# Start-up of the kernel: how the first layer's pre-norm gain reaches the normalized activations, with the warm-up matmuls and issue ordering around it

A Trainium2 kernel in Tile, reviewed for correctness before it was run.

## The reference

~~~python
import jax, jax.numpy as jnp
from jax import lax
import numpy as np
D_MODEL = 1024
BATCH = 1
SEQ = 256
DEPTH = 2
POOL_GROUPS = 4
POOL_WINDOWS = (2, 4, 8, 16)
POOL_WIDTH = 3 * D_MODEL // 8
POOL_GROUP_DIM = POOL_WIDTH // POOL_GROUPS
CONV_WIDTH = 3 * D_MODEL // 8
HEAD_DIM = 64
DIL_CONFIGS = ((128, 1), (512, 4), (2048, 16))
HEADS_PER_GROUP = 4
ATTN_HEADS = HEADS_PER_GROUP * len(DIL_CONFIGS)
ATTN_WIDTH = ATTN_HEADS * HEAD_DIM
ATTN_OUT_WIDTH = HEADS_PER_GROUP * HEAD_DIM
ROT_DIM = HEAD_DIM // 4
ROPE_THETA = 500000.0
QUERY_BLOCK = 128
N_BRANCHES = 3
IN_SPLITS = (POOL_WIDTH, CONV_WIDTH, CONV_WIDTH, CONV_WIDTH, ATTN_WIDTH, ATTN_WIDTH, ATTN_WIDTH, N_BRANCHES * D_MODEL)
IN_WIDTH = POOL_WIDTH + 3 * CONV_WIDTH + 3 * ATTN_WIDTH + N_BRANCHES * D_MODEL
MEM_LEN = 256
MEM_HEADS = 4
MEM_HEAD_DIM = D_MODEL // 8
MEM_WIDTH = MEM_HEADS * MEM_HEAD_DIM
D_FF = ((8 * D_MODEL // 3 + 127) // 128) * 128
CONV_K = 3
RMS_EPS = 1e-6
kernel_name = "hybrid_gated_pool_conv_dilattn_block"
def rmsnorm(x, g):
    xf = x.astype(jnp.float32)
    y = xf * lax.rsqrt(jnp.mean(xf * xf, axis=-1, keepdims=True) + RMS_EPS)
    return (y * g.astype(jnp.float32)).astype(x.dtype)
def split_cols(u, sizes):
    outs, start = [], 0
    for s in sizes:
        outs.append(u[..., start:start + s])
        start += s
    return outs
def causal_dwconv(u, w):
    k, c = w.shape
    return lax.conv_general_dilated(
        u, w[:, None, :].astype(u.dtype), window_strides=(1,), padding=((k - 1, 0),),
        dimension_numbers=("NWC", "WIO", "NWC"), feature_group_count=c)
def rope_tables(positions):
    inv = ROPE_THETA ** (-jnp.arange(0, ROT_DIM, 2, dtype=jnp.float32) / ROT_DIM)
    ang = positions.astype(jnp.float32)[..., None] * inv
    return jnp.cos(ang)[:, :, None, :], jnp.sin(ang)[:, :, None, :]
def apply_partial_rope(u, cos, sin):
    half = ROT_DIM // 2
    uf = u[..., :ROT_DIM].astype(jnp.float32)
    u1, u2 = uf[..., :half], uf[..., half:]
    rot = jnp.concatenate([u1 * cos - u2 * sin, u2 * cos + u1 * sin], axis=-1).astype(u.dtype)
    return jnp.concatenate([rot, u[..., ROT_DIM:]], axis=-1)
def multiscale_pool(u, pool_w, pool_scale):
    b, s, _ = u.shape
    ug = u.reshape(b, s, POOL_GROUPS, POOL_GROUP_DIM).astype(jnp.float32)
    cs = jnp.cumsum(ug, axis=1)
    t = jnp.arange(s)
    outs = []
    for g, w in enumerate(POOL_WINDOWS):
        c = cs[:, :, g]
        prev = jnp.pad(c, ((0, 0), (w, 0), (0, 0)))[:, :s]
        cnt = jnp.minimum(t + 1, w).astype(jnp.float32)[None, :, None]
        outs.append((c - prev) / cnt - ug[:, :, g])
    pooled = jnp.stack(outs, axis=2)
    mixed = jnp.einsum("bsgc,gcd->bsgd", pooled, pool_w.astype(jnp.float32))
    return (mixed.reshape(b, s, POOL_WIDTH) * pool_scale.astype(jnp.float32)).astype(u.dtype)
def dilated_attention(q, k, v):
    b, s, _, hd = q.shape
    ng = len(DIL_CONFIGS)
    def grp(u):
        return u.reshape(b, s, ng, HEADS_PER_GROUP, hd).transpose(2, 0, 3, 1, 4)
    qg, kg, vg = grp(q), grp(k), grp(v)
    scale = hd ** -0.5
    def block(bi):
        start = bi * QUERY_BLOCK
        t = start + jnp.arange(QUERY_BLOCK)
        qb = lax.dynamic_slice_in_dim(qg, start, QUERY_BLOCK, axis=3)
        outs, lses = [], []
        for g, (window, dil) in enumerate(DIL_CONFIGS):
            offs = jnp.arange(window // dil + 1) * dil
            idx = t[:, None] - offs[None, :]
            valid = idx >= 0
            idx = jnp.maximum(idx, 0)
            kk = jnp.take(kg[g], idx, axis=2)
            vv = jnp.take(vg[g], idx, axis=2)
            sc = jnp.einsum("bhqd,bhqkd->bhqk", qb[g], kk).astype(jnp.float32) * scale
            sc = jnp.where(valid, sc, -jnp.inf)
            m = jnp.max(sc, axis=-1, keepdims=True)
            p = jnp.exp(sc - m)
            den = jnp.sum(p, axis=-1, keepdims=True)
            o = jnp.einsum("bhqk,bhqkd->bhqd", p, vv.astype(jnp.float32)) / den
            outs.append(o)
            lses.append(m + jnp.log(den))
        wts = jax.nn.softmax(jnp.stack(lses, axis=0), axis=0)
        return jnp.sum(wts * jnp.stack(outs, axis=0), axis=0).astype(q.dtype)
    out = lax.map(block, jnp.arange(s // QUERY_BLOCK))
    return out.transpose(1, 0, 3, 2, 4).reshape(b, s, ATTN_OUT_WIDTH)
def memory_cross_attention(h, mem_n, w_q, w_kv, w_o):
    b, s, _ = h.shape
    q = (h @ w_q).reshape(b, s, MEM_HEADS, MEM_HEAD_DIM)
    kv = mem_n @ w_kv
    k = kv[..., :MEM_WIDTH].reshape(b, -1, MEM_HEADS, MEM_HEAD_DIM)
    v = kv[..., MEM_WIDTH:].reshape(b, -1, MEM_HEADS, MEM_HEAD_DIM)
    sc = jnp.einsum("bshd,bmhd->bhsm", q, k).astype(jnp.float32) * (MEM_HEAD_DIM ** -0.5)
    p = jax.nn.softmax(sc, axis=-1)
    o = jnp.einsum("bhsm,bmhd->bshd", p, v.astype(jnp.float32)).astype(h.dtype)
    return o.reshape(b, s, MEM_WIDTH) @ w_o
def setup_inputs(seed: int = 0) -> dict:
    key = jax.random.key(seed)
    ks = jax.random.split(key, 32)
    f32 = jnp.float32
    def nrm(k, shape, fan_in):
        return jax.random.normal(k, shape, f32) * (fan_in ** -0.5)
    def gain(k, n):
        return 1.0 + 0.05 * jax.random.normal(k, (DEPTH, n), f32)
    return {
        "x": jax.random.normal(ks[0], (BATCH, SEQ, D_MODEL), f32),
        "mem": jax.random.normal(ks[1], (BATCH, MEM_LEN, D_MODEL), f32),
        "positions": jnp.broadcast_to(jnp.arange(SEQ, dtype=jnp.int32), (BATCH, SEQ)),
        "norm_mix_pre": gain(ks[2], D_MODEL),
        "norm_mix_post": gain(ks[3], D_MODEL),
        "w_in": nrm(ks[4], (DEPTH, D_MODEL, IN_WIDTH), D_MODEL),
        "pool_w": nrm(ks[5], (DEPTH, POOL_GROUPS, POOL_GROUP_DIM, POOL_GROUP_DIM), POOL_GROUP_DIM),
        "pool_scale": 1.0 + 0.1 * jax.random.normal(ks[6], (DEPTH, POOL_WIDTH), f32),
        "conv_b_w": nrm(ks[7], (DEPTH, CONV_K, CONV_WIDTH), CONV_K),
        "w_branch_a": nrm(ks[8], (DEPTH, POOL_WIDTH, D_MODEL), POOL_WIDTH),
        "w_branch_b": nrm(ks[9], (DEPTH, CONV_WIDTH, D_MODEL), CONV_WIDTH),
        "w_branch_c": nrm(ks[10], (DEPTH, ATTN_OUT_WIDTH, D_MODEL), ATTN_OUT_WIDTH),
        "w_out": nrm(ks[11], (DEPTH, D_MODEL, D_MODEL), D_MODEL),
        "norm_mem_pre": gain(ks[12], D_MODEL),
        "norm_mem_post": gain(ks[13], D_MODEL),
        "norm_memkv": gain(ks[14], D_MODEL),
        "w_mq": nrm(ks[15], (DEPTH, D_MODEL, MEM_WIDTH), D_MODEL),
        "w_mkv": nrm(ks[16], (DEPTH, D_MODEL, 2 * MEM_WIDTH), D_MODEL),
        "w_mo": nrm(ks[17], (DEPTH, MEM_WIDTH, D_MODEL), MEM_WIDTH),
        "norm_ffn_pre": gain(ks[18], D_MODEL),
        "norm_ffn_post": gain(ks[19], D_MODEL),
        "w_up": nrm(ks[20], (DEPTH, D_MODEL, 2 * D_FF), D_MODEL),
        "conv_ffn_w": nrm(ks[21], (DEPTH, CONV_K, D_FF), CONV_K),
        "w_down": nrm(ks[22], (DEPTH, D_FF, D_MODEL), D_FF),
    }
def reference(x, mem, positions, norm_mix_pre, norm_mix_post, w_in, pool_w, pool_scale, conv_b_w,
              w_branch_a, w_branch_b, w_branch_c, w_out, norm_mem_pre, norm_mem_post, norm_memkv,
              w_mq, w_mkv, w_mo, norm_ffn_pre, norm_ffn_post, w_up, conv_ffn_w, w_down):
    b, s, d = x.shape
    cos, sin = rope_tables(positions)
    cos, sin = cos.astype(x.dtype), sin.astype(x.dtype)
    for l in range(DEPTH):
        h = rmsnorm(x, norm_mix_pre[l])
        a_in, b_x, b_b, b_c, q, k, v, gate_in = split_cols(h @ w_in[l], IN_SPLITS)
        br_a = multiscale_pool(a_in, pool_w[l], pool_scale[l]) @ w_branch_a[l]
        br_b = (b_b * causal_dwconv(b_c * b_x, conv_b_w[l])) @ w_branch_b[l]
        q = apply_partial_rope(q.reshape(b, s, ATTN_HEADS, HEAD_DIM), cos, sin)
        k = apply_partial_rope(k.reshape(b, s, ATTN_HEADS, HEAD_DIM), cos, sin)
        v = v.reshape(b, s, ATTN_HEADS, HEAD_DIM)
        br_c = dilated_attention(q, k, v) @ w_branch_c[l]
        gates = jax.nn.sigmoid(gate_in.astype(jnp.float32)).astype(x.dtype).reshape(b, s, N_BRANCHES, d)
        merged = gates[:, :, 0] * br_a + gates[:, :, 1] * br_b + gates[:, :, 2] * br_c
        x = x + rmsnorm(merged @ w_out[l], norm_mix_post[l])
        h = rmsnorm(x, norm_mem_pre[l])
        mem_n = rmsnorm(mem, norm_memkv[l])
        x = x + rmsnorm(memory_cross_attention(h, mem_n, w_mq[l], w_mkv[l], w_mo[l]), norm_mem_post[l])
        h = rmsnorm(x, norm_ffn_pre[l])
        u = h @ w_up[l]
        ua, ub = u[..., :D_FF], u[..., D_FF:]
        y = (jax.nn.silu(causal_dwconv(ua, conv_ffn_w[l])) * ub) @ w_down[l]
        x = x + rmsnorm(y, norm_ffn_post[l])
    return x
_drawn_inputs = setup_inputs
def setup_inputs(seed=0):
    import zlib
    import numpy as np
    out = dict(_drawn_inputs(seed))
    spreads = {}
    factors = {}
    for name, (base, spread) in spreads.items():
        noise = np.random.default_rng([zlib.crc32(name.encode()), seed]).standard_normal(out[name].shape)
        drawn = base * np.exp(spread * noise) if base else spread * noise
        out[name] = __import__('jax').numpy.asarray(drawn.astype(out[name].dtype))
    for name, factor in factors.items():
        out[name] = (out[name] * factor).astype(out[name].dtype)
    return out
~~~

## The kernel before

This version passed the check below.

~~~python
import math
from contextlib import ExitStack
import numpy as np
import concourse.bass as bass
import concourse.tile as tile
from concourse import mybir
from concourse._compat import with_exitstack
F32 = mybir.dt.float32
F32R = mybir.dt.float32r
I32 = mybir.dt.int32
AF = mybir.ActivationFunctionType
ALU = mybir.AluOpType
AX = mybir.AxisListType
P = 128
RAW = 5
WB = 7
K1 = 6
K2 = 4
PIECES = 2
TAIL = 6
AT_OUT = 5
AT_V = 4
AT_V0 = 2
AT_MO = 3
AT_UP = 5
RUN_IN = (2, 4)
FIRST = (2, 5)
DURING = (1, 4, 3, 0)
D = 1024
S = 256
DEPTH = 2
KC = D // P
POOL_W = 384
CONV_W = 384
ATT_W = 768
WINDOWS = (2, 4, 8, 16)
GROUP = POOL_W // len(WINDOWS)
DILS = ((128, 1), (512, 4), (2048, 16))
HG = 4
HD = 64
ROT = 16
THETA = 500000.0
MH = 4
MD = 128
FF = 2816
NF = FF // P
EPS = 1e-6
MASKED = -3.0e38
COL_Q = POOL_W + 3 * CONV_W
COL_K = COL_Q + ATT_W
COL_V = COL_K + ATT_W
COL_G = COL_V + ATT_W
C_ID = 0
C_MASK = C_ID + P
C_WINV = C_MASK + 5 * P
C_TOP = C_WINV + 3
C_RC = C_TOP + 3
C_INV = C_RC + 48
C_N = C_INV + 1
V_KV = 0
V_PS = V_KV + KC
V_CB = V_PS + 3
V_CF = V_CB + 9
V_N = V_CF + 3 * NF
TWO_PI = 2.0 * math.pi
MAGIC = 12582912.0
def _pieces(value, first_bit, width, n):
    out, rest, bit = [], value, first_bit
    for _ in range(n):
        unit = 2.0 ** (bit - width + 1)
        piece = math.floor(rest / unit) * unit
        out.append(piece)
        rest -= piece
        bit -= width
    return out
def _constants():
    c = np.zeros((P, C_N), np.float32)
    c[:, C_ID:C_ID + P] = np.eye(P)
    own = [2 * np.arange(P) + half for half in range(2)]
    blocks = ((0, 0, 1), (0, 0, 0), (1, 0, 0), (2, 0, 0), (0, 1, 0))
    for n, (g, qh, kh) in enumerate(blocks):
        window, dil = DILS[g]
        off = own[qh][:, None] - own[kh][None, :]
        ok = (off >= 0) & (off % dil == 0) & (off <= (window // dil) * dil)
        c[:, C_MASK + n * P:C_MASK + (n + 1) * P] = np.where(ok, 0.0, MASKED)
    for ch in range(3):
        feat = ch * P + np.arange(P)
        w = np.array(WINDOWS)[feat // GROUP]
        c[:, C_WINV + ch] = 1.0 / w
        c[:, C_TOP + ch] = (w == w.max())
        c[:, C_RC + 16 * ch:C_RC + 16 * (ch + 1)] = 1.0 / np.minimum(np.arange(16)[None, :] + 1, w[:, None])
    half = ROT // 2
    inv = (np.float32(THETA) ** (-np.arange(0, ROT, 2, dtype=np.float32) / np.float32(ROT))).astype(np.float32)
    for base in (0, HD):
        c[base:base + half, C_INV] = -inv
        c[base + half:base + ROT, C_INV] = inv
    return c
@with_exitstack
def kernel_body(
    ctx: ExitStack,
    tc: tile.TileContext,
    cst: bass.AP,
    x: bass.AP,
    mem: bass.AP,
    positions: bass.AP,
    norm_mix_pre: bass.AP,
    norm_mix_post: bass.AP,
    w_in: bass.AP,
    pool_w: bass.AP,
    pool_scale: bass.AP,
    conv_b_w: bass.AP,
    w_branch_a: bass.AP,
    w_branch_b: bass.AP,
    w_branch_c: bass.AP,
    w_out: bass.AP,
    norm_mem_pre: bass.AP,
    norm_mem_post: bass.AP,
    norm_memkv: bass.AP,
    w_mq: bass.AP,
    w_mkv: bass.AP,
    w_mo: bass.AP,
    norm_ffn_pre: bass.AP,
    norm_ffn_post: bass.AP,
    w_up: bass.AP,
    conv_ffn_w: bass.AP,
    w_down: bass.AP,
    out: bass.AP,
):
    nc = tc.nc
    te, ve, se, gp = nc.tensor, nc.vector, nc.scalar, nc.gpsimd
    pool = ctx.enter_context(tc.tile_pool(name="sb", bufs=1))
    psum = ctx.enter_context(tc.tile_pool(name="ps", bufs=4, space=bass.MemoryType.PSUM))
    def mm_bank():
        return psum.tile([P, 512], F32, tag="mm", name="mm", bufs=4)
    def at_bank():
        return psum.tile([P, 512], F32, tag="at", name="at", bufs=2)
    def tr_bank():
        return psum.tile([P, 512], F32, tag="tr", name="tr", bufs=2)
    def small(cols=1):
        return pool.tile([P, cols], F32, tag="small", name="small", bufs=16)
    BESIDE = 64
    def placed(shape, dt, tag, name, off, cols, bufs=1, cols_more=64):
        n = math.prod(shape[1:])
        v = pool.tile([P, cols + cols_more], dt, tag=tag, name=name, bufs=bufs)[:, off // 4:off // 4 + n]
        if len(shape) == 3:
            return v.rearrange("p (a b) -> p a b", a=shape[1])
        if len(shape) == 4:
            return v.rearrange("p (a b c) -> p a b c", a=shape[1], b=shape[2])
        return v
    def slot(shape, dt=F32, name="big", off=0):
        return placed(shape, dt, "big", name, off, D, 8)
    def k1(shape=(P, S), dt=F32, name="k1"):
        return pool.tile(list(shape), dt, tag="k1", name=name, bufs=K1)
    def k2(shape=(P, 2, S), dt=F32, name="k2"):
        return pool.tile(list(shape), dt, tag="k2", name=name, bufs=K2)
    def half_of(ap, t):
        if len(ap.shape) == 2:
            return ap.rearrange("p (i r) -> p i r", r=2)[:, :, t]
        return ap.rearrange("p k (i r) -> p k i r", r=2)[:, :, :, t]
    def split(hi, lo, src):
        return (se.copy(out=hi, in_=src),
                ve.tensor_tensor(out=lo, in0=src, in1=hi.bitcast(F32), op=ALU.subtract))
    pool.tile([P, D], F32, tag="raw", name="raw", bufs=RAW)
    pool.tile([P, BESIDE // 4], F32, tag="gap", name="gap")
    for part in ("whi", "wlo"):
        pool.tile([P, D], F32R, tag=part, name=part, bufs=WB)
    for l in range(DEPTH):
        pool.tile([P, V_N], F32, tag=f"cols{l}", name=f"cols{l}")
    split_ends, squares = [], []
    def unit(ap, shape):
        raw = pool.tile(shape, F32, tag="raw", name="raw", bufs=RAW)
        nc.sync.dma_start(out=raw, in_=ap)
        hi = pool.tile(shape, F32R, tag="whi", name="whi", bufs=WB)
        lo = pool.tile(shape, F32R, tag="wlo", name="wlo", bufs=WB)
        flat = "p k c -> p (k c)" if len(shape) == 3 else "p c -> p c"
        rv, hv, lv = [a.rearrange(flat) for a in (raw, hi, lo)]
        for n in range(PIECES):
            c = slice(n * D // PIECES, (n + 1) * D // PIECES)
            split_ends.append(split(hv[:, c], lv[:, c], rv[:, c]))
        return hi, lo
    def unit_cols(w, c0, half):
        return unit(
            w[half * 512:(half + 1) * 512, c0:c0 + 256].rearrange("(kc p) c -> p kc c", p=P),
            [P, 4, 256])
    def unit_row(w, kc):
        return unit(w[kc * P:(kc + 1) * P, :], [P, D])
    def product_t(w, c0, act, between=None):
        ps = mm_bank()
        for half in range(2):
            hi, lo = unit_cols(w, c0, half)
            if half == 1 and between is not None:
                between()
            for b in range(2):
                cs = slice(b * P, (b + 1) * P)
                for kc in range(4):
                    k = half * 4 + kc
                    ah, al = act(k)
                    o = ps[:, b * S:(b + 1) * S]
                    first = half == 0 and b == 0 and kc == 0
                    last = half == 1 and b == 1 and kc == 3
                    te.matmul(o, lhsT=hi[:, kc, cs], rhs=ah, start=first, stop=False)
                    te.matmul(o, lhsT=hi[:, kc, cs], rhs=al, start=False, stop=False)
                    te.matmul(o, lhsT=lo[:, kc, cs], rhs=ah, start=False, stop=last)
        return ps
    def chunk_a(banks, wu, ah, al, first, last):
        hi, lo = wu
        order = [(n, ps) for n in range(2) for ps in range(3)]
        if not last:
            order.sort(key=lambda e: e[1] == 2)
        for n, ps in order:
            cs = slice(n * 512, (n + 1) * 512)
            te.matmul(banks[n], lhsT=al if ps == 2 else ah, rhs=(lo if ps == 1 else hi)[:, cs],
                      start=first and ps == 0, stop=last and ps == 2)
    def product_a(w, nk, act, on_tile, tail, before):
        units = [None] * nk
        banks = ([mm_bank(), mm_bank()], [mm_bank(), mm_bank()])
        cut = max(0, nk - tail)
        def go(k, t):
            ah, al = act(k)
            chunk_a(banks[t], units[k], half_of(ah, t), half_of(al, t), k == 0, k == nk - 1)
        for k in range(nk):
            units[k] = unit_row(w, k)
            go(k, 0)
            if k < cut:
                go(k, 1)
        finish = on_tile(0, banks[0])
        for k in range(cut, nk):
            if k == min(cut + before, nk - 1):
                finish()
            go(k, 1)
        return on_tile(1, banks[1])
    x_sb = [pool.tile([P, D], F32, tag=f"x{t}", name=f"x{t}") for t in range(2)]
    cs_sb = pool.tile([P, C_N], F32, tag="cst", name="cst_sb")
    halves = [slice(0, 512), slice(512, 1024)]
    def load_x(t):
        for c in halves:
            nc.sync.dma_start(out=x_sb[t][:, c], in_=x[0, :, c].rearrange("(i r) d -> r i d", r=2)[t])
    ident = cs_sb[:, C_ID:C_ID + P]
    mask = cs_sb[:, C_MASK:C_MASK + 5 * P]
    half_c = pool.tile([P, 1], F32, tag="halfc", name="half_c")
    ve.memset(half_c, -0.5)
    warm = small()
    se.activation(warm, half_c, AF.Square)
    def gain(vec):
        g = pool.tile([P, D], F32, tag="gain", name="gain", bufs=2)
        for c in halves:
            nc.sync.dma_start(out=g[:, c], in_=vec[c].partition_broadcast(P))
        return g
    def rstd_of(ms, extra=None):
        r = small()
        if extra is None:
            ve.tensor_scalar(out=r, in0=ms, scalar1=EPS, scalar2=None, op0=ALU.add)
        else:
            ve.tensor_scalar(out=r, in0=ms, scalar1=extra, scalar2=EPS, op0=ALU.add, op1=ALU.add)
        q = small()
        gp.tensor_tensor(out=q, in0=r, in1=half_c, op=ALU.pow)
        return q
    def mean_square(parts, junk):
        ms = small(2)
        for n in range(2):
            squares.append(se.activation(junk[:, halves[n]], parts[n], AF.Square, scale=1.0 / 32.0,
                                         accum_out=ms[:, n:n + 1]))
        return rstd_of(ms[:, 0:1], ms[:, 1:2])
    scaled = []
    def pre_norm(t, g, dst, junk=None):
        if not isinstance(g, list):
            g = [g[:, c] for c in halves]
        xg = pool.tile([P, D], F32, tag="nb", name="xg", bufs=2)
        if junk is None:
            junk = pool.tile([P, D], F32, tag="na", name="junk", bufs=2)
        for n in range(2):
            scaled.append(ve.tensor_tensor(out=xg[:, halves[n]], in0=x_sb[t][:, halves[n]], in1=g[n], op=ALU.mult))
        r = mean_square([x_sb[t][:, c] for c in halves], junk)
        hi, lo = dst
        for n in range(2):
            scaled.append(ve.tensor_scalar(out=xg[:, halves[n]], in0=xg[:, halves[n]], scalar1=r, scalar2=None,
                                           op0=ALU.mult))
        def finish():
            for n in range(2):
                ps = tr_bank()
                for i in range(4):
                    k = n * 4 + i
                    te.transpose(ps[:, i * P:(i + 1) * P], xg[:, k * P:(k + 1) * P], ident)
                pv = ps.rearrange("p (k t) -> p k t", k=4)
                ends = split(half_of(hi[:, n * 4:n * 4 + 4, :], t), half_of(lo[:, n * 4:n * 4 + 4, :], t), pv)
            return ends
        return finish
    def post_norm(t, banks, g, parts=halves):
        og = pool.tile([P, D], F32, tag="na", name="og", bufs=2)
        junk = pool.tile([P, D], F32, tag="nb", name="junk2", bufs=2)
        r = mean_square(banks, junk)
        for n in range(2):
            ve.tensor_tensor(out=og[:, halves[n]], in0=banks[n], in1=g[:, halves[n]], op=ALU.mult)
        for c in parts:
            ve.scalar_tensor_tensor(out=x_sb[t][:, c], in0=og[:, c], scalar=r, in1=x_sb[t][:, c],
                                    op0=ALU.mult, op1=ALU.add)
        return og
    def boundary(t, banks, g_post, g_pre, dst):
        og = post_norm(t, banks, g_post)
        return pre_norm(t, g_pre, dst, og)
    def new_h():
        hi = pool.tile([P, KC, S], F32R, tag="hhi", name="hhi")
        lo = pool.tile([P, KC, S], F32R, tag="hlo", name="hlo")
        return hi, lo
    def value_unit(l, n):
        return unit_cols(w_in[l], COL_V + 256 * (n // 2), n % 2)
    row = pool.tile([P, D], F32, tag="gain", name="row", bufs=2)
    ones = pool.tile([P, D], F32, tag="gain", name="ones", bufs=2)
    ve.memset(ones[:, 0:S], 1.0)
    nc.scalar.dma_start(out=row[0:1, :], in_=norm_mix_pre[0:1, :])
    load_x(0)
    def run_in(n):
        idle = tr_bank()
        for _ in range(n):
            te.matmul(idle[:, 0:S], lhsT=ones[:, 0:P], rhs=ones[:, 0:S], start=True, stop=True)
    run_in(RUN_IN[0])
    spread = [at_bank(), at_bank()]
    for n in range(2):
        te.matmul(spread[n], lhsT=ones[0:1, 0:P], rhs=row[0:1, halves[n]], start=True, stop=True)
    run_in(RUN_IN[1])
    h = new_h()
    finish = pre_norm(0, spread, h)
    with tc.issue_after(scaled[-1].ins):
        v_units = [value_unit(0, 0)]
    nc.sync.dma_start(out=cs_sb[:, 0:P], in_=cst[:, 0:P])
    ends = finish()
    with tc.issue_after(ends[0].ins), tc.issue_after(ends[1].ins):
        v_units += [value_unit(0, 1)]
    load_x(1)
    with tc.issue_after(split_ends[-1][0].ins), tc.issue_after(split_ends[-1][1].ins):
        finish = pre_norm(1, spread, h)
    with tc.issue_after(squares[-1].ins), tc.issue_after(scaled[-3].ins):
        v_units += [value_unit(0, 2)]
    with tc.issue_after(scaled[-1].ins):
        v_units += [value_unit(0, 3)]
    cols = []
    def feature_columns():
        for l in range(DEPTH):
            rows = pool.tile([V_N, P], F32, tag="rows", name="rows")
            for src, r0, n in (
                (norm_memkv[l].rearrange("(r p) -> r p", p=P), V_KV, KC),
                (pool_scale[l].rearrange("(r p) -> r p", p=P), V_PS, 3),
                (conv_b_w[l].rearrange("k (r p) -> (k r) p", p=P), V_CB, 9),
                (conv_ffn_w[l].rearrange("k (r p) -> (k r) p", p=P), V_CF, 3 * NF),
            ):
                nc.sync.dma_start(out=rows[r0:r0 + n, :], in_=src)
            ps = at_bank()
            te.transpose(ps[:, :V_N], rows, ident[:V_N, :V_N])
            col = pool.tile([P, V_N], F32, tag=f"cols{l}", name=f"cols{l}")
            ve.tensor_copy(out=col, in_=ps[:, :V_N])
            cols.append(col)
    memT = pool.tile([P, KC, S], F32, tag="memT", name="memT")
    def prepare_memory():
        for t in range(2):
            mt = slot([P, D], name="mt")
            nc.gpsimd.dma_start(out=mt, in_=mem[0, t * P:(t + 1) * P, :])
            sq = slot([P, D], name="sq")
            ms = small()
            se.activation(sq, mt, AF.Square, scale=1.0 / 32.0, accum_out=ms)
            r = rstd_of(ms)
            ve.tensor_scalar(out=sq, in0=mt, scalar1=r, scalar2=None, op0=ALU.mult)
            for n in range(2):
                ps = at_bank()
                for i in range(4):
                    k = n * 4 + i
                    te.transpose(ps[:, i * P:(i + 1) * P], sq[:, k * P:(k + 1) * P], ident)
                se.copy(out=memT[:, n * 4:n * 4 + 4, t * P:(t + 1) * P],
                        in_=ps.rearrange("p (k t) -> p k t", k=4))
    rope_c = pool.tile([P, S], F32, tag="ropec", name="rope_c")
    rope_s = pool.tile([P, S], F32, tag="ropes", name="rope_s")
    def prepare_rope():
        pos_i = pool.tile([P, S], I32, tag="k1", name="pos_i", bufs=K1)
        nc.sync.dma_start(out=pos_i, in_=positions[0].partition_broadcast(P))
        a = k1(name="ang")
        ve.tensor_copy(out=a, in_=pos_i)
        ve.tensor_scalar(out=a, in0=a, scalar1=cs_sb[:, C_INV:C_INV + 1], scalar2=None, op0=ALU.mult)
        big = TWO_PI * 2.0 ** 15
        pb = _pieces(big, 17, 10, 5)
        pc = _pieces(TWO_PI, 2, 8, 5)
        n1 = k1(name="n1")
        n2 = k1(name="n2")
        r = k1(name="red")
        def nearest(dst, src, period):
            ve.tensor_scalar(out=dst, in0=src, scalar1=1.0 / period, scalar2=MAGIC, op0=ALU.mult, op1=ALU.add)
            ve.tensor_scalar(out=dst, in0=dst, scalar1=MAGIC, scalar2=None, op0=ALU.subtract)
        def take(n, piece, dst=None, src=None):
            ve.scalar_tensor_tensor(out=r if dst is None else dst, in0=n, scalar=-piece,
                                    in1=r if src is None else src, op0=ALU.mult, op1=ALU.add)
        nearest(n1, a, big)
        take(n1, pb[0], src=a)
        take(n1, pb[1])
        take(n1, pb[2], dst=a)
        nearest(n2, a, TWO_PI)
        take(n2, pc[0])
        take(n1, pb[2])
        take(n2, pc[1])
        take(n1, pb[3])
        take(n2, pc[2])
        take(n2, pc[3])
        take(n1, pb[4])
        take(n2, pc[4])
        nearest(n1, r, TWO_PI)
        take(n1, float(np.float32(TWO_PI)))
        take(n1, TWO_PI - float(np.float32(TWO_PI)))
        pi_f = 3.1415925
        ve.tensor_scalar(out=r, in0=r, scalar1=pi_f, scalar2=-pi_f, op0=ALU.min, op1=ALU.max)
        se.activation(rope_s, r, AF.Sin)
        se.activation(a, r, AF.Sin, scale=0.5)
        ve.tensor_tensor(out=a, in0=a, in1=a, op=ALU.mult)
        ve.tensor_scalar(out=rope_c, in0=a, scalar1=-2.0, scalar2=1.0, op0=ALU.mult, op1=ALU.add)
    swap = [i ^ 8 if i < ROT else i for i in range(32)]
    wbd = pool.tile([P, 7 * P], F32, tag="wbd", name="wbd")
    wbd_at = (0, 2 * P, 4 * P)
    gp.memset(wbd, 0.0)
    def mixers(l, h, units, finish):
        w = w_in[l]
        hh, hl = h
        act = lambda k: (hh[:, k, :], hl[:, k, :])
        v = [[slot([P, ATT_W], F32R, name="v", off=BESIDE) for _ in range(2)] for _ in range(2)]
        if l == 0:
            turns = [(0, n) for n in range(AT_V0 + 1)] + [(1, n) for n in range(AT_V0 + 1)]
            turns += [(t, n) for n in range(AT_V0 + 1, 6) for t in range(2)]
            at = (0, AT_V0 - 1)
        else:
            turns = [(t, n) for t in range(2) for n in range(6)]
            at = (0, AT_V - 1)
        banks = [[None] * 3 for _ in range(2)]
        for t, n in turns:
            j, half = n // 2, n % 2
            if half == 0:
                banks[t][j] = banks[t][0] if j == 1 else mm_bank()
            ps = banks[t][j]
            o = ps[:, 0:256] if j != 1 else ps[:, 256:512]
            uh, ul = units[n]
            for kc in range(4):
                k = half * 4 + kc
                ah, al = half_of(hh[:, k, :], t), half_of(hl[:, k, :], t)
                te.matmul(o, lhsT=ah, rhs=uh[:, kc, :], start=k == 0, stop=False)
                te.matmul(o, lhsT=ah, rhs=ul[:, kc, :], start=False, stop=False)
                te.matmul(o, lhsT=al, rhs=uh[:, kc, :], start=False, stop=k == KC - 1)
            if n == 3:
                split(v[t][0][:, 0:512], v[t][1][:, 0:512], ps)
            elif n == 5:
                split(v[t][0][:, 512:768], v[t][1][:, 512:768], ps[:, 0:256])
            if (t, n) == at:
                ends = finish()
                if l == 0:
                    with tc.issue_after(ends[0].ins), tc.issue_after(ends[1].ins):
                        units += [value_unit(0, n) for n in range(4, 6)]
                    nc.sync.dma_start(out=cs_sb[:, P:C_N], in_=cst[:, P:C_N])
        if l == 0:
            prepare_rope()
            feature_columns()
        col = cols[l]
        qk = [slot([P, 2, 2, S], name=f"qk{g}") for g in range(3)]
        for which, c0 in ((0, COL_Q), (1, COL_K)):
            for g in range(3):
                ps = product_t(w, c0 + 256 * g, act)
                part = k2([P, 512], name="part")
                ve.stream_shuffle(out=part, in_=ps, mask=swap)
                pv = part.rearrange("p (b t) -> p b t", b=2)
                dst = qk[g][:, which]
                ve.tensor_tensor(out=dst, in0=ps.rearrange("p (b t) -> p b t", b=2),
                                 in1=rope_c.unsqueeze(1).broadcast_to([P, 2, S]), op=ALU.mult)
                ve.tensor_tensor(out=pv, in0=pv, in1=rope_s.unsqueeze(1).broadcast_to([P, 2, S]), op=ALU.mult)
                ve.tensor_tensor(out=dst, in0=dst, in1=pv, op=ALU.add)
        for g in range(4):
            r0 = g * GROUP
            while r0 < (g + 1) * GROUP:
                ch = r0 // P
                r1 = min((g + 1) * GROUP, (ch + 1) * P)
                nc.sync.dma_start(
                    out=wbd[r0 - ch * P:r1 - ch * P, wbd_at[ch] + g * GROUP:wbd_at[ch] + (g + 1) * GROUP],
                    in_=pool_w[l, g, r0 - g * GROUP:r1 - g * GROUP, :])
                r0 = r1
        ma = [placed([P, 3, S], F32R, f"ma{i}", f"ma{i}", 0, 3 * S) for i in range(2)]
        mb = [placed([P, 3, S], F32R, f"mb{i}", f"mb{i}", 0, 3 * S) for i in range(2)]
        u, bx, bb, z = [None] * 3, [None] * 3, [None] * 3, [None] * 3
        def pooled(ch):
            uc = u[ch]
            cur = k1(name="r1")
            ve.tensor_copy(out=cur[:, 0:1], in_=uc[:, 0:1])
            ve.tensor_tensor(out=cur[:, 1:S], in0=uc[:, 1:S], in1=uc[:, 0:S - 1], op=ALU.add)
            for lev in range(1, ch + 2):
                sh = 1 << lev
                nxt = k1(name="r2")
                ve.tensor_copy(out=nxt[:, 0:sh], in_=cur[:, 0:sh])
                if lev == ch + 1:
                    ve.scalar_tensor_tensor(out=nxt[:, sh:S], in0=cur[:, 0:S - sh],
                                            scalar=cs_sb[:, C_TOP + ch:C_TOP + ch + 1],
                                            in1=cur[:, sh:S], op0=ALU.mult, op1=ALU.add)
                else:
                    ve.tensor_tensor(out=nxt[:, sh:S], in0=cur[:, 0:S - sh], in1=cur[:, sh:S], op=ALU.add)
                cur = nxt
            res = k1(name="pooled")
            ve.tensor_tensor(out=res[:, 0:16], in0=cur[:, 0:16],
                             in1=cs_sb[:, C_RC + 16 * ch:C_RC + 16 * (ch + 1)], op=ALU.mult)
            ve.tensor_tensor(out=res[:, 0:16], in0=res[:, 0:16], in1=uc[:, 0:16], op=ALU.subtract)
            ve.scalar_tensor_tensor(out=res[:, 16:S], in0=cur[:, 16:S],
                                    scalar=cs_sb[:, C_WINV + ch:C_WINV + ch + 1],
                                    in1=uc[:, 16:S], op0=ALU.mult, op1=ALU.subtract)
            return res
        def short_conv(i):
            zz = z[i]
            tap = lambda j: col[:, V_CB + 3 * j + i:V_CB + 3 * j + i + 1]
            y = k1(name="cy")
            se.mul(out=y, in_=zz, mul=tap(2))
            ve.scalar_tensor_tensor(out=y[:, 1:S], in0=zz[:, 0:S - 1], scalar=tap(1), in1=y[:, 1:S],
                                    op0=ALU.mult, op1=ALU.add)
            ve.scalar_tensor_tensor(out=y[:, 2:S], in0=zz[:, 0:S - 2], scalar=tap(0), in1=y[:, 2:S],
                                    op0=ALU.mult, op1=ALU.add)
            return y
        conv = [None] * 3
        pl = [None] * 3
        def place(kind, i, src):
            if kind == "a":
                u[i] = k1(name="u")
                se.copy(out=u[i], in_=src)
                pl[i] = pooled(i)
            elif kind == "x":
                bx[i] = k1(name="bx")
                se.copy(out=bx[i], in_=src)
            elif kind == "c":
                z[i] = k1(name="z")
                ve.tensor_tensor(out=z[i], in0=src, in1=bx[i], op=ALU.mult)
                conv[i] = short_conv(i)
            else:
                y = conv[i]
                ve.tensor_tensor(out=y, in0=src, in1=y, op=ALU.mult)
                split(mb[0][:, i, :], mb[1][:, i, :], y)
        names = [(kind, i) for kind in "axbc" for i in range(3)]
        def take_pair(pair):
            ps = product_t(w, 256 * pair, act)
            for b in range(2):
                kind, i = names[2 * pair + b]
                src = ps[:, b * S:(b + 1) * S]
                if kind == "b" and conv[i] is None:
                    bb[i] = k1(name="bb")
                    se.copy(out=bb[i], in_=src)
                    continue
                place(kind, i, src)
                if kind == "c" and bb[i] is not None:
                    place("b", i, bb[i])
            if pair in (0, 1) and all(c is not None for c in pl):
                for o in range(3):
                    if o != 1:
                        pmo = at_bank()
                    srcs = [c for c in range(3) if abs(c - o) <= 1]
                    dst = pmo[:, (o % 2) * S:(o % 2) * S + S]
                    for n, c in enumerate(srcs):
                        te.matmul(dst, lhsT=wbd[:, wbd_at[c] + o * P:wbd_at[c] + (o + 1) * P], rhs=pl[c],
                                  start=n == 0, stop=n == len(srcs) - 1)
                    sc1 = col[:, V_PS + o:V_PS + o + 1]
                    se.mul(out=ma[0][:, o, :], in_=dst, mul=sc1)
                    ve.scalar_tensor_tensor(out=ma[1][:, o, :], in0=dst, scalar=sc1,
                                            in1=ma[0][:, o, :].bitcast(F32), op0=ALU.mult, op1=ALU.subtract)
        for pair in FIRST:
            take_pair(pair)
        oc = [pool.tile([P, 2, S], F32R, tag=f"oc{i}", name=f"oc{i}") for i in range(2)]
        blocks = ([(0, 1), (0, 0), (1, 0), (2, 0)], [(0, 1), (1, 1), (2, 1), (0, 0)])
        def scores(t, blk):
            two = pool.tile([P, 2, 512], F32, tag="na", name="sc", bufs=2)
            banks = [at_bank(), at_bank()]
            for e, (g, kh) in enumerate(blocks[t]):
                for b in range(2):
                    rows = slice(b * HD, (b + 1) * HD)
                    te.matmul(banks[b][:, e * P:(e + 1) * P], lhsT=half_of(qk[g][rows, 0, blk, :], t),
                              rhs=half_of(qk[g][rows, 1, blk, :], kh), start=True, stop=True)
            for b in range(2):
                sc, ps = two[:, b], banks[b]
                ve.scalar_tensor_tensor(out=sc, in0=ps, scalar=HD ** -0.5, in1=mask[:, t * P:t * P + 512],
                                        op0=ALU.mult, op1=ALU.add)
                nm, den, rd = small(), small(), small()
                ve.tensor_reduce(out=nm, in_=sc, axis=AX.X, op=ALU.max, negate=True)
                se.activation(sc, sc, AF.Exp, bias=nm, accum_out=den)
                ve.reciprocal(out=rd, in_=den)
                ve.tensor_scalar(out=sc, in0=sc, scalar1=rd, scalar2=None, op0=ALU.mult)
            return two
        def turned(two):
            pt = [pool.tile([P, 2, 4, P], F32R, tag="nb", name="pt", bufs=2) for _ in range(2)]
            for b in range(2):
                ps = tr_bank()
                for e in range(4):
                    te.transpose(ps[:, e * P:(e + 1) * P], two[:, b, e * P:(e + 1) * P], ident)
                split(pt[0][:, b], pt[1][:, b], ps.rearrange("p (c s) -> p c s", c=4))
            return pt
        def values(t, blk, pt):
            po = at_bank()
            for e, (g, kh) in enumerate(blocks[t]):
                c = slice(g * 256 + blk * P, g * 256 + (blk + 1) * P)
                te.matmul(po[:, :S], lhsT=v[kh][0][:, c], rhs=pt[0][:, :, e, :], start=e == 0, stop=False)
                te.matmul(po[:, :S], lhsT=v[kh][0][:, c], rhs=pt[1][:, :, e, :], start=False, stop=False)
                te.matmul(po[:, :S], lhsT=v[kh][1][:, c], rhs=pt[0][:, :, e, :], start=False, stop=e == 3)
            for b in range(2):
                rows = slice(b * HD, (b + 1) * HD)
                split(half_of(oc[0][rows, blk, :], t), half_of(oc[1][rows, blk, :], t), po[rows, b * P:(b + 1) * P])
        order = [(t, blk) for t in range(2) for blk in range(HG // 2)]
        ahead = scores(*order[0])
        for n, at in enumerate(order):
            take_pair(DURING[n])
            pt = turned(ahead)
            if n + 1 < len(order):
                ahead = scores(*order[n + 1])
            values(*at, pt)
        if l == 0:
            prepare_memory()
        mg = [slot([P, 2, 2, S], name=f"mg{i}") for i in range(2)]
        mgs = [mg[j // 2][:, j % 2] for j in range(4)]
        msplit = []
        for br, (wb, src, nk) in enumerate(((w_branch_a[l], ma, 3), (w_branch_b[l], mb, 3), (w_branch_c[l], oc, 2))):
            units = []
            for j in range(4):
                gps = product_t(w, COL_G + br * D + 256 * j, act)
                sg = k2(name="sg")
                se.activation(sg, gps.rearrange("p (b t) -> p b t", b=2), AF.Sigmoid)
                if j == 0:
                    units = [unit_row(wb, k) for k in range(nk)]
                ps = at_bank()
                for b in range(2):
                    o = ps[:, b * S:(b + 1) * S]
                    for k in range(nk):
                        uh, ul = units[k]
                        cs = slice(j * 256 + b * P, j * 256 + (b + 1) * P)
                        te.matmul(o, lhsT=uh[:, cs], rhs=src[0][:, k, :], start=k == 0, stop=False)
                        te.matmul(o, lhsT=uh[:, cs], rhs=src[1][:, k, :], start=False, stop=False)
                        te.matmul(o, lhsT=ul[:, cs], rhs=src[0][:, k, :], start=False, stop=k == nk - 1)
                pv = ps.rearrange("p (b t) -> p b t", b=2)
                if br == 0:
                    ve.tensor_tensor(out=mgs[j], in0=pv, in1=sg, op=ALU.mult)
                else:
                    ve.tensor_tensor(out=sg, in0=pv, in1=sg, op=ALU.mult)
                    ve.tensor_tensor(out=mgs[j], in0=mgs[j], in1=sg, op=ALU.add)
                if br == 2:
                    m2 = slot([P, 2, 2, S], F32R, name="m2", off=2 * BESIDE)
                    split(m2[:, 0], m2[:, 1], mgs[j])
                    msplit.append(m2)
        return lambda k: (msplit[k // 2][:, 0, k % 2, :], msplit[k // 2][:, 1, k % 2, :])
    def memory_split(l):
        mh = [slot([P, 4, S], F32R, name=f"mh{i}") for i in range(2)]
        ml = [slot([P, 4, S], F32R, name=f"ml{i}") for i in range(2)]
        for k in range(KC):
            g = cols[l][:, V_KV + k:V_KV + k + 1]
            se.mul(out=mh[k // 4][:, k % 4, :], in_=memT[:, k, :], mul=g)
            ve.scalar_tensor_tensor(out=ml[k // 4][:, k % 4, :], in0=memT[:, k, :], scalar=g,
                                    in1=mh[k // 4][:, k % 4, :].bitcast(F32), op0=ALU.mult, op1=ALU.subtract)
        return lambda k: (mh[k // 4][:, k % 4, :], ml[k // 4][:, k % 4, :])
    def memory_keys(l, act, finish):
        km = [slot([P, MH, S], F32R, name="km") for _ in range(2)]
        for j in range(2):
            ps = product_t(w_mkv[l], 256 * j, act, finish if j == 1 else None)
            c = slice(2 * j, 2 * j + 2)
            split(km[0][:, c, :], km[1][:, c, :], ps.rearrange("p (b t) -> p b t", b=2))
        return km
    def memory_values(l, act):
        vm = pool.tile([P, 2, MH * MD], F32, tag="na", name="vm", bufs=2)
        banks = [mm_bank(), mm_bank()]
        for j in range(2):
            for half in range(2):
                uh, ul = unit_cols(w_mkv[l], 512 + 256 * j, half)
                for t in range(2):
                    ts = slice(t * P, (t + 1) * P)
                    o = banks[t][:, j * 256:(j + 1) * 256]
                    for kc in range(4):
                        k = half * 4 + kc
                        ah, al = act(k)
                        te.matmul(o, lhsT=ah[:, ts], rhs=uh[:, kc, :], start=k == 0, stop=False)
                        te.matmul(o, lhsT=ah[:, ts], rhs=ul[:, kc, :], start=False, stop=False)
                        te.matmul(o, lhsT=al[:, ts], rhs=uh[:, kc, :], start=False, stop=k == KC - 1)
        for t in range(2):
            se.copy(out=vm[:, t, :], in_=banks[t])
        return vm
    def cross(l, h, km, mem_act, on_tile):
        hh, hl = h
        act = lambda k: (hh[:, k, :], hl[:, k, :])
        q = [slot([P, MH, S], F32R, name="q", off=BESIDE) for _ in range(2)]
        for j in range(2):
            ps = product_t(w_mq[l], 256 * j, act)
            c = slice(2 * j, 2 * j + 2)
            split(q[0][:, c, :], q[1][:, c, :], ps.rearrange("p (b t) -> p b t", b=2))
        sc_f = MD ** -0.5
        probs = []
        for t in range(2):
            pt = pool.tile([P, 2 * MH, P], F32, tag="nb", name="ptm", bufs=2)
            for j in range(2):
                ps = at_bank()
                pv = ps.rearrange("p (b s) -> p b s", b=2)
                for b in range(2):
                    hd = 2 * j + b
                    qh, ql = half_of(q[0][:, hd, :], t), half_of(q[1][:, hd, :], t)
                    te.matmul(pv[:, b, :], lhsT=qh, rhs=km[0][:, hd, :], start=True, stop=False)
                    te.matmul(pv[:, b, :], lhsT=qh, rhs=km[1][:, hd, :], start=False, stop=False)
                    te.matmul(pv[:, b, :], lhsT=ql, rhs=km[0][:, hd, :], start=False, stop=True)
                nm = small(2)
                ve.tensor_reduce(out=nm, in_=pv, axis=AX.X, op=ALU.max, negate=True)
                ve.tensor_scalar(out=nm, in0=nm, scalar1=sc_f, scalar2=None, op0=ALU.mult)
                den = small(2)
                pr = k2(name="pr")
                for b in range(2):
                    se.activation(pr[:, b, :], pv[:, b, :], AF.Exp, bias=nm[:, b:b + 1], scale=sc_f,
                                  accum_out=den[:, b:b + 1])
                rd = small(2)
                ve.reciprocal(out=rd, in_=den)
                for b in range(2):
                    ve.tensor_scalar(out=pr[:, b, :], in0=pr[:, b, :], scalar1=rd[:, b:b + 1], scalar2=None, op0=ALU.mult)
                ps = tr_bank()
                for b in range(2):
                    for c in range(2):
                        te.transpose(ps[:, (2 * b + c) * P:(2 * b + c + 1) * P], pr[:, b, c * P:(c + 1) * P], ident)
                ve.tensor_copy(out=pt[:, 4 * j:4 * j + 4, :], in_=ps.rearrange("p (c s) -> p c s", c=4))
            probs.append(pt)
        vm = memory_values(l, mem_act)
        ot = [slot([P, MH, S], F32R, name=n, off=2 * BESIDE) for n in ("oth", "otl")]
        def attend(t):
            for j in range(2):
                po = at_bank()
                for c in range(2):
                    for b in range(2):
                        hd = 2 * j + b
                        te.matmul(po[:, b * P:(b + 1) * P], lhsT=vm[:, c, hd * MD:(hd + 1) * MD],
                                  rhs=probs[t][:, 4 * j + 2 * b + c, :], start=c == 0 and b == 0, stop=c == 1 and b == 1)
                split(half_of(ot[0][:, 2 * j:2 * j + 2, :], t), half_of(ot[1][:, 2 * j:2 * j + 2, :], t),
                      po[:, :S].rearrange("p (h t) -> p h t", h=2))
        banks = ([mm_bank(), mm_bank()], [mm_bank(), mm_bank()])
        def project(t, k):
            chunk_a(banks[t], units[k], half_of(ot[0][:, k, :], t), half_of(ot[1][:, k, :], t), k == 0, k == MH - 1)
        attend(0)
        units = [unit_row(w_mo[l], k) for k in range(MH)]
        for k in range(MH):
            project(0, k)
        attend(1)
        finish = on_tile(0, banks[0])
        for k in range(MH):
            if k == AT_MO:
                finish()
            project(1, k)
        return on_tile(1, banks[1])
    def products_staged(ws, act, finish):
        units = [[unit_cols(w, c0, half) for half in range(2)] for w, c0 in ws]
        banks, toks = [], []
        for t in range(2):
            for i in range(len(ws)):
                if t == 0:
                    banks.append(mm_bank())
                    toks.append(k2(name="tok"))
                o = banks[i][:, t * S:(t + 1) * S]
                for half in range(2):
                    if (t, 2 * i + half) == (0, AT_UP):
                        finish()
                    uh, ul = units[i][half]
                    for kc in range(4):
                        k = half * 4 + kc
                        ah, al = act(k)
                        ah, al = half_of(ah, t), half_of(al, t)
                        te.matmul(o, lhsT=ah, rhs=uh[:, kc, :], start=k == 0, stop=False)
                        te.matmul(o, lhsT=ah, rhs=ul[:, kc, :], start=False, stop=False)
                        te.matmul(o, lhsT=al, rhs=uh[:, kc, :], start=False, stop=k == KC - 1)
                se.copy(out=toks[i][:, t, :], in_=o)
        res = []
        for i in range(len(ws)):
            ps = mm_bank()
            for t in range(2):
                for b in range(2):
                    te.transpose(half_of(ps[:, b * S:(b + 1) * S], t), toks[i][:, t, b * P:(b + 1) * P], ident)
            res.append(ps)
        return res
    def ffn(l, h, finish):
        hh, hl = h
        act = lambda k: (hh[:, k, :], hl[:, k, :])
        col = cols[l]
        early = products_staged([(w_up[l], 0), (w_up[l], FF), (w_up[l], 256)], act, finish)
        ys = []
        for j in range(NF // 2):
            pa = early.pop(0) if early else product_t(w_up[l], 256 * j, act)
            pb = early.pop(0) if early else product_t(w_up[l], FF + 256 * j, act)
            c = k2(name="cf")
            for b in range(2):
                f = 2 * j + b
                tap = lambda i: col[:, V_CF + NF * i + f:V_CF + NF * i + f + 1]
                src = pa[:, b * S:(b + 1) * S]
                cb = c[:, b, :]
                se.mul(out=cb, in_=src, mul=tap(2))
                ve.scalar_tensor_tensor(out=cb[:, 1:S], in0=src[:, 0:S - 1], scalar=tap(1), in1=cb[:, 1:S],
                                        op0=ALU.mult, op1=ALU.add)
                ve.scalar_tensor_tensor(out=cb[:, 2:S], in0=src[:, 0:S - 2], scalar=tap(0), in1=cb[:, 2:S],
                                        op0=ALU.mult, op1=ALU.add)
            se.activation(c, c, AF.Silu)
            ve.tensor_tensor(out=c, in0=pb.rearrange("p (b t) -> p b t", b=2), in1=c, op=ALU.mult)
            if j < 8:
                y = slot([P, 2, 2, S], F32R, name="y", off=2 * BESIDE)
                yh, yl = y[:, 0], y[:, 1]
            else:
                tg = ("ma", "mb", "oc")[j - 8]
                yh, yl = [pool.tile([P, 2, S], F32R, tag=f"{tg}{i}", name=f"y{tg}{i}") if tg == "oc" else
                          placed([P, 2, S], F32R, f"{tg}{i}", f"y{tg}{i}", 2 * BESIDE, 3 * S) for i in range(2)]
            split(yh, yl, c)
            ys.append((yh, yl))
        return lambda k: (ys[k // 2][0][:, k % 2, :], ys[k // 2][1][:, k % 2, :])
    for l in range(DEPTH):
        act = mixers(l, h, v_units if l == 0 else [value_unit(l, n) for n in range(6)], finish)
        mem_act = memory_split(l)
        g1, g2 = gain(norm_mix_post[l]), gain(norm_mem_pre[l])
        h = new_h()
        finish = product_a(w_out[l], KC, act, lambda t, banks: boundary(t, banks, g1, g2, h), TAIL, AT_OUT)
        km = memory_keys(l, mem_act, finish)
        g3, g4 = gain(norm_mem_post[l]), gain(norm_ffn_pre[l])
        h2 = new_h()
        finish = cross(l, h, km, mem_act, lambda t, banks: boundary(t, banks, g3, g4, h2))
        act = ffn(l, h2, finish)
        g5 = gain(norm_ffn_post[l])
        if l + 1 < DEPTH:
            g6 = gain(norm_mix_pre[l + 1])
            h = new_h()
        def last(t, banks):
            if l + 1 < DEPTH:
                return boundary(t, banks, g5, g6, h)
            parts = halves if t == 0 else [slice(0, 512), slice(512, 768), slice(768, 1024)]
            post_norm(t, banks, g5, parts)
            for c in parts:
                nc.sync.dma_start(out=out[0, :, c].rearrange("(i r) d -> r i d", r=2)[t], in_=x_sb[t][:, c])
            return lambda: None
        finish = product_a(w_down[l], NF, act, last, TAIL, AT_OUT)
_INS = ['x', 'mem', 'positions', 'norm_mix_pre', 'norm_mix_post', 'w_in', 'pool_w', 'pool_scale', 'conv_b_w',
        'w_branch_a', 'w_branch_b', 'w_branch_c', 'w_out', 'norm_mem_pre', 'norm_mem_post', 'norm_memkv',
        'w_mq', 'w_mkv', 'w_mo', 'norm_ffn_pre', 'norm_ffn_post', 'w_up', 'conv_ffn_w', 'w_down']
_OUTS = [((1, S, D), 'float32')]
def kernel(**inputs):
    import numpy as _np
    import concourse.bacc as _bacc
    import concourse.tile as _tile
    from concourse import mybir as _mybir
    from concourse.bass_utils import run_bass_kernel_spmd as _run
    nc = _bacc.Bacc("TRN2", target_bir_lowering=False, num_devices=1)
    arrays, args = {}, []
    c = _constants()
    arrays["in_cst_dram"] = c
    args.append(nc.dram_tensor("in_cst_dram", c.shape, F32, kind="ExternalInput").ap())
    for name in _INS:
        a = _np.ascontiguousarray(inputs[name])
        arrays[f"in_{name}_dram"] = a
        args.append(nc.dram_tensor(f"in_{name}_dram", a.shape, _mybir.dt.from_np(a.dtype), kind="ExternalInput").ap())
    for i, (shape, dtype) in enumerate(_OUTS):
        dt = _mybir.dt.from_np(_np.dtype(dtype))
        args.append(nc.dram_tensor(f"out_{i}_dram", shape, dt, kind="ExternalOutput").ap())
    with _tile.TileContext(nc) as tc:
        kernel_body(tc, *args)
    r = _run(nc, [arrays], core_ids=[0])
    got = tuple(r.results[0][f"out_{i}_dram"] for i in range(len(_OUTS)))
    return got[0]
~~~

## The change

The first pre-norm no longer spreads its gain row over all partitions through ones-matmuls into two PSUM banks. The gain is loaded as eight rows of 128, turned into a [128, 8] column block by one small transpose, and applied per partition while the transposed activations leave PSUM. This takes a full-width multiply off the Vector engine on the start-up path and frees a PSUM bank. The warm-up matmuls become one run of seven, and the issue-order hints are re-anchored to instructions that still exist.

~~~diff
--- before.py
+++ after.py
@@ -22,9 +22,9 @@
 AT_V = 4
 AT_V0 = 2
 AT_MO = 3
 AT_UP = 5
-RUN_IN = (2, 4)
+RUN_IN = 7
 FIRST = (2, 5)
 DURING = (1, 4, 3, 0)
 D = 1024
 S = 256
@@ -261,29 +261,38 @@
             squares.append(se.activation(junk[:, halves[n]], parts[n], AF.Square, scale=1.0 / 32.0,
                                          accum_out=ms[:, n:n + 1]))
         return rstd_of(ms[:, 0:1], ms[:, 1:2])
     scaled = []
-    def pre_norm(t, g, dst, junk=None):
-        if not isinstance(g, list):
-            g = [g[:, c] for c in halves]
+    def pre_norm(t, g, dst, junk=None, col=None):
         xg = pool.tile([P, D], F32, tag="nb", name="xg", bufs=2)
         if junk is None:
             junk = pool.tile([P, D], F32, tag="na", name="junk", bufs=2)
-        for n in range(2):
-            scaled.append(ve.tensor_tensor(out=xg[:, halves[n]], in0=x_sb[t][:, halves[n]], in1=g[n], op=ALU.mult))
+        src = x_sb[t]
+        if col is None:
+            for n in range(2):
+                ve.tensor_tensor(out=xg[:, halves[n]], in0=x_sb[t][:, halves[n]], in1=g[:, halves[n]], op=ALU.mult)
+            src = xg
         r = mean_square([x_sb[t][:, c] for c in halves], junk)
         hi, lo = dst
         for n in range(2):
-            scaled.append(ve.tensor_scalar(out=xg[:, halves[n]], in0=xg[:, halves[n]], scalar1=r, scalar2=None,
+            scaled.append(ve.tensor_scalar(out=xg[:, halves[n]], in0=src[:, halves[n]], scalar1=r, scalar2=None,
                                            op0=ALU.mult))
         def finish():
             for n in range(2):
                 ps = tr_bank()
                 for i in range(4):
                     k = n * 4 + i
                     te.transpose(ps[:, i * P:(i + 1) * P], xg[:, k * P:(k + 1) * P], ident)
-                pv = ps.rearrange("p (k t) -> p k t", k=4)
-                ends = split(half_of(hi[:, n * 4:n * 4 + 4, :], t), half_of(lo[:, n * 4:n * 4 + 4, :], t), pv)
+                if col is None:
+                    pv = ps.rearrange("p (k t) -> p k t", k=4)
+                    ends = split(half_of(hi[:, n * 4:n * 4 + 4, :], t), half_of(lo[:, n * 4:n * 4 + 4, :], t), pv)
+                    continue
+                for i in range(4):
+                    k = n * 4 + i
+                    hk, lk = half_of(hi[:, k, :], t), half_of(lo[:, k, :], t)
+                    ends = (se.mul(out=hk, in_=ps[:, i * P:(i + 1) * P], mul=col[:, k:k + 1]),
+                            ve.scalar_tensor_tensor(out=lk, in0=ps[:, i * P:(i + 1) * P], scalar=col[:, k:k + 1],
+                                                    in1=hk.bitcast(F32), op0=ALU.mult, op1=ALU.subtract))
             return ends
         return finish
     def post_norm(t, banks, g, parts=halves):
         og = pool.tile([P, D], F32, tag="na", name="og", bufs=2)
@@ -303,34 +312,32 @@
         lo = pool.tile([P, KC, S], F32R, tag="hlo", name="hlo")
         return hi, lo
     def value_unit(l, n):
         return unit_cols(w_in[l], COL_V + 256 * (n // 2), n % 2)
-    row = pool.tile([P, D], F32, tag="gain", name="row", bufs=2)
+    rows8 = pool.tile([P, D], F32, tag="gain", name="rows8", bufs=2)
     ones = pool.tile([P, D], F32, tag="gain", name="ones", bufs=2)
     ve.memset(ones[:, 0:S], 1.0)
-    nc.scalar.dma_start(out=row[0:1, :], in_=norm_mix_pre[0:1, :])
     load_x(0)
-    def run_in(n):
-        idle = tr_bank()
-        for _ in range(n):
-            te.matmul(idle[:, 0:S], lhsT=ones[:, 0:P], rhs=ones[:, 0:S], start=True, stop=True)
-    run_in(RUN_IN[0])
-    spread = [at_bank(), at_bank()]
-    for n in range(2):
-        te.matmul(spread[n], lhsT=ones[0:1, 0:P], rhs=row[0:1, halves[n]], start=True, stop=True)
-    run_in(RUN_IN[1])
+    nc.sync.dma_start(out=rows8[0:KC, 0:P], in_=norm_mix_pre[0].rearrange("(r p) -> r p", p=P))
+    nc.sync.dma_start(out=cs_sb[:, 0:P], in_=cst[:, 0:P])
+    idle = tr_bank()
+    for _ in range(RUN_IN):
+        te.matmul(idle[:, 0:S], lhsT=ones[:, 0:P], rhs=ones[:, 0:S], start=True, stop=True)
+    turned_rows = at_bank()
+    te.transpose(turned_rows[:, :KC], rows8[0:KC, 0:P], ident[:KC, :KC])
+    spread = ones[:, S:S + KC]
+    ve.tensor_copy(out=spread, in_=turned_rows[:, :KC])
     h = new_h()
-    finish = pre_norm(0, spread, h)
+    finish = pre_norm(0, None, h, col=spread)
     with tc.issue_after(scaled[-1].ins):
         v_units = [value_unit(0, 0)]
-    nc.sync.dma_start(out=cs_sb[:, 0:P], in_=cst[:, 0:P])
     ends = finish()
     with tc.issue_after(ends[0].ins), tc.issue_after(ends[1].ins):
         v_units += [value_unit(0, 1)]
     load_x(1)
     with tc.issue_after(split_ends[-1][0].ins), tc.issue_after(split_ends[-1][1].ins):
-        finish = pre_norm(1, spread, h)
-    with tc.issue_after(squares[-1].ins), tc.issue_after(scaled[-3].ins):
+        finish = pre_norm(1, None, h, col=spread)
+    with tc.issue_after(squares[-1].ins), tc.issue_after(split_ends[1][1].ins):
         v_units += [value_unit(0, 2)]
     with tc.issue_after(scaled[-1].ins):
         v_units += [value_unit(0, 3)]
     cols = []
~~~

## The check

The check is the build for the chip, then a run in the instruction-level simulator with its race detector on. The run must end, and the outputs must be finite and agree with the reference within bounds. The ways it can end:

A. it passes
B. a data race: two accesses to the same memory (SBUF, PSUM or DRAM) that nothing orders, a PSUM bank conflict among them
C. a semaphore race: a wait that different increments can meet, or an increment or clear that is not ordered with a wait and can change what the wait sees
D. deadlock or hang: instructions wait on each other for ever, whether the build finds the cycle, the simulator stops, or the run times out
E. NaN or inf turns up in an output or on the way
F. wrong values: finite, but they differ from the reference by more than the check allows
G. a read of memory that was never written or still holds another tile's data, or an access out of bounds
H. the build refuses the kernel: no space, an operand or instruction that the hardware rules do not allow, or a check of the builder such as low-precision accumulation
I. the chip stops the program with an error

## The review, before the run

**Layout of the new gain.** `norm_mix_pre[0].rearrange("(r p) -> r p", p=P)` puts `g[k*128+p]` at `rows8[k, p]`. The transpose with `ident[:KC, :KC]` gives `turned_rows[p, k]`, and `spread` is its copy. In `finish`, `ps[:, i*P:(i+1)*P]` holds features `k*128+p` with `k = n*4+i`, and it is scaled by `col[:, k:k+1]`. Indices agree. `half_of(hi[:, k, :], t)` takes the 2-D branch and addresses the same token slots as the old 3-D form.

**Uninitialised reads.** Only `rows8[0:KC, 0:P]` is written, and only that is read. `ones` gets columns 0:256 from the memset and 256:264 from the `tensor_copy`. The idle matmuls read 0:256, and the scalars read 256:264. `xg` is no longer filled by a multiply, but `tensor_scalar` writes both halves from `src = x_sb[t]` before any transpose. `ident` is needed earlier now, and its DMA moved ahead of the first transpose.

**Lifetime of `spread`.** It is a view of `ones`, tag "gain", two slots. Its last reader is the second `finish`, called in `mixers` at turn (0, 1). The next tiles of the tag, `g1, g2`, are made after `mixers` returns, so the DMAs into the slot of `ones` wait for the release. `finish` depends on nothing traced after them, so there is no cycle.

**PSUM.** Tags still total 4+2+2 = 8 banks. "at" holds one start-up bank where it held two, and "tr" holds one idle bank. Four ACT/DVE pairs now drain one bank, so `se.mul` for k+1 could meet the DVE read for k. The Trainium skill's page on PSUM counts read against read in one bank and quadrant as a collision. Tile serializes same-bank pairs of two engines within a tensor. The passing version already had the same shape in `ffn`, where `se.mul` of b=1 and the DVE taps of b=0 share `pa`. Within a pair, `in1=hk.bitcast(F32)` orders DVE after ACT.

**Operand rules.** `se.mul` from PSUM to F32R with a [P,1] scale, followed by `scalar_tensor_tensor` mult/subtract, is the pattern already used for `ma`. There is one PSUM tensor input per DVE instruction, and every operand starts at partition 0. The fp32 transpose of 8 rows matches the 86-row one in `feature_columns`.

**Issue order.** `scaled` now holds two entries per `pre_norm`, both `tensor_scalar`, so `scaled[-1]` still names the last scaling. The removed index `scaled[-3]` is replaced by `split_ends[1][1]`. With `PIECES = 2`, that is the DVE half of the last piece of `value_unit(0, 0)`, traced earlier. Every edge points backward:
- Unit 1 follows `ends`.
- `pre_norm(1)` follows unit 1's split.
- Unit 2's ACT work follows `squares[-1]`.
- Unit 3's DVE work follows `scaled[-1]`.

First writes of `whi`/`wlo` keep code order. Six value units fit seven slots, and `raw` (five) recycles after unit 0's split.

**Other callers.** `boundary` passes `g_pre` as a tile and leaves `col=None`. Both halves are multiplied by `g[:, halves[n]]`, and the old split and `continue` path returns `ends`. No use of `row`, `run_in` or `RUN_IN[...]` remains.

**Numerics.** The product is now (x·r)·g instead of (x·g)·r, an fp32 rounding difference. `hi` is the rounded product and `lo` is the fp32 product minus `hi`, so the two-term split keeps its precision. The seven idle matmuls give finite values that nobody reads.

**Least trust.** The drain loop in `finish` deserves it: two engines alternate on one bank, and `ends` now comes from `se.mul` and `scalar_tensor_tensor`, whose `.ins` was not used before. Both are closed by Tile's bank tracking and by the same instructions appearing elsewhere.

A 0.93, B 0.015, C 0.005, D 0.015, E 0.005, F 0.01, G 0.005, H 0.01, I 0.005

Forecast: A

## The result

The version passed the check. It also gave the right result on a Trainium2 chip.

## Why

**Where the gain sits.** `norm_mix_pre[0].rearrange("(r p) -> r p", p=P)` puts feature `k*128+p` in row `k`, column `p`. The transpose with `ident[:KC, :KC]` makes that `[p, k]`. In `finish`, transposed block `i` of bank `n` holds feature block `k = n * 4 + i`, and `mul=col[:, k:k+1]` takes the matching column. Using `i` in place of `k` there would give the second half of the features the first half's gain, finite and wrong (not run).

**Only written bytes are read.** Eight rows of `rows8` are loaded, and the transpose reads exactly `rows8[0:KC, 0:P]`. Transposing all 128 rows would read 120 rows that the kernel never wrote into that tile. `xg` has no multiply in front of it on the new path. `src = x_sb[t]` makes the `tensor_scalar` its first writer, and both halves are written before the PE reads them. Keeping `in0=xg` would have read an unwritten tile (not run).

**The identity arrives earlier.** The load `nc.sync.dma_start(out=cs_sb[:, 0:P], in_=cst[:, 0:P])` now stands before the transpose of `rows8`, so Tile sees a writer followed by a reader. In its old place, after `value_unit(0, 0)`, the new transpose would have been traced before any write of `ident` (not run). The second load of `cs_sb` covers columns `P:C_N` only.

**Lifetime of the gain columns.** `spread` is `ones[:, S:S + KC]`, columns 256 to 263, clear of the memset and of the idle matmuls, which use 0 to 255. Its last reader is the `finish` for `t = 1`, called in `mixers` at `(t, n) == at`, with `at = (0, 1)`. The next tiles of tag "gain" are `g1, g2`, made after `mixers` returns. Their loads therefore wait for readers already traced, and none of those readers waits for them.

**One bank, two draining engines.** For each `k`, `se.mul` and `scalar_tensor_tensor` read the same columns of one bank. The read of `hk` orders the Vector instruction after the Scalar one of the same `k`. Between `k` and the next, Tile's serialization of same-bank pairs keeps the engines apart. The `ffn` convolution of the passing version already reads a bank in this way. Hand-written synchronization with only the `hk` dependency would leave the next `se.mul` free to meet the Vector read.

**The split stays accurate.** `lo` is the fp32 product minus the stored bits of `hi`, so a rounding in `hi` is carried into `lo`. `ma` and `memory_split` use the same pair of instructions. Moving the gain after the row scale changes only fp32 rounding.

**Issue hints.** Each `issue_after` names an instruction traced earlier. `split_ends[1][1]` is the Vector half of the second piece of the first unit, since `PIECES = 2`. All these edges point back in code order, so the hints alone form no cycle; the slot waits are a separate question, and the build that passed found no deadlock. With two entries per `pre_norm`, `scaled[-3]` would still have named an earlier instruction. The replacement therefore changes which earlier Vector instruction unit 2 queues behind; the form with `scaled[-3]` was not run.

**Not settled.** The pass shows that the whole works. It does not show which of these orderings was ever close to being needed, nor whether the start-up got faster.

## On a chip

The check counts a PSUM bank conflict among the data races, but nothing shown here says whether it covers two reads of one bank; the Trainium skill's page "PSUM — Partial Sum Buffer" says that even two reads by different engines in one bank and quadrant collide and can return wrong data. For this version the reported chip run gave the right result, and the ordering rests on Tile's same-bank serialization, not on timing.

## The review in hindsight

The forecast was right. The steps that decided it were the index walk from `rows8[k, p]` to `col[:, k:k+1]`, the lifetime of `spread` against `g1, g2`, and the check that "Every edge points backward". Each was closed by lines of code.

One step was thinner than it looked. The review noted that `ends` now comes from `se.mul` and `scalar_tensor_tensor`, "whose `.ins` was not used before", and called that closed "by the same instructions appearing elsewhere". Those other uses discard the return value, so they do not show that it has an `.ins`. Only the build that passed shows it.

The review also did not work out what would have happened had the identity load kept its old place. It noted that `ident` is needed earlier and that its load moved ahead, which was enough for the verdict.

## What to carry to other kernels

When a change gives a constant or a scratch tile an earlier first use, check that its load is written before that use, and that every byte the new instruction reads has a writer. When a closure holds a view of a rotating tile, find the closure's last call and compare it with the next tile of the same tag. When a scale moves across a transpose, follow one feature index from the load to the scalar column. When PSUM drains are split into smaller pieces on two engines, ask what keeps those engines apart on the bank from one piece to the next.
